# A change to a kernel

A Trainium2 kernel in raw Bass. Each change is traced through the code before it is run; then its result is given, and at the end why.

## The inputs

From the reference program:

~~~python
D_MODEL = 1024
BATCH = 1
SEQ = 256
DEPTH = 2
BLOCK = 128
EPS = 1e-6
ROPE_BASE = 10000.0
MLA_HEADS = 8
MLA_NOPE = 64
MLA_ROPE = 32
MLA_V = 64
MLA_Q_RANK = 384
MLA_KV_RANK = 256
RET_HEADS = 8
RET_DK = 64
RET_DV = 128
SWA_HEADS = 16
SWA_KV_HEADS = 2
SWA_DIM = 64
WINDOW = 128
SB_HEADS = 8
SB_DIM = 64
D_FF = 3584
N_EXPERTS = 8
TOP_K = 2
MOE_BLOCK = 256
AB_SPLITS = (MLA_Q_RANK, MLA_KV_RANK, MLA_ROPE, RET_HEADS * RET_DK, RET_HEADS * RET_DK, RET_HEADS * RET_DV, RET_HEADS * RET_DV)
AB_IN = sum(AB_SPLITS)
AB_MIX = MLA_HEADS * MLA_V + RET_HEADS * RET_DV
CD_SPLITS = (SWA_HEADS * SWA_DIM, SWA_KV_HEADS * SWA_DIM, SWA_KV_HEADS * SWA_DIM, SB_HEADS * SB_DIM, SB_HEADS * SB_DIM, SB_HEADS * SB_DIM)
CD_IN = sum(CD_SPLITS)
CD_MIX = SWA_HEADS * SWA_DIM + SB_HEADS * SB_DIM
kernel_name = "hybrid_mla_retention_swa_stickbreak_moe"
_drawn_inputs = setup_inputs
def setup_inputs(seed: int = 0) -> dict:
    key = jax.random.key(seed)
    ks = iter(jax.random.split(key, 32))
    NE = (DEPTH + 1) // 2
    NO = DEPTH // 2
    def w(shape, fan_in):
        return jax.random.normal(next(ks), shape, jnp.float32) * (fan_in ** -0.5)
    def gain(shape):
        return 1.0 + 0.02 * jax.random.normal(next(ks), shape, jnp.float32)
    return {
        'x': jax.random.normal(next(ks), (BATCH, SEQ, D_MODEL), jnp.float32),
        'ab_norm': gain((NE, D_MODEL)),
        'ab_w_in': w((NE, D_MODEL, AB_IN), D_MODEL),
        'mla_q_norm': gain((NE, MLA_Q_RANK)),
        'mla_w_uq': w((NE, MLA_Q_RANK, MLA_HEADS * (MLA_NOPE + MLA_ROPE)), MLA_Q_RANK),
        'mla_kv_norm': gain((NE, MLA_KV_RANK)),
        'mla_w_ukv': w((NE, MLA_KV_RANK, MLA_HEADS * (MLA_NOPE + MLA_V)), MLA_KV_RANK),
        'ret_gn': gain((NE, RET_HEADS * RET_DV)),
        'ab_w_out': w((NE, AB_MIX, D_MODEL), AB_MIX),
        'ffn_norm': gain((NE, D_MODEL)),
        'ffn_w_gate': w((NE, D_MODEL, D_FF), D_MODEL),
        'ffn_w_up': w((NE, D_MODEL, D_FF), D_MODEL),
        'ffn_w_down': w((NE, D_FF, D_MODEL), D_FF),
        'cd_norm': gain((NO, D_MODEL)),
        'cd_w_in': w((NO, D_MODEL, CD_IN), D_MODEL),
        'swa_sinks': 0.5 * jax.random.normal(next(ks), (NO, SWA_HEADS), jnp.float32),
        'cd_w_out': w((NO, CD_MIX, D_MODEL), CD_MIX),
        'moe_norm': gain((NO, D_MODEL)),
        'moe_router': w((NO, D_MODEL, N_EXPERTS), D_MODEL),
        'moe_w_gate': w((NO, N_EXPERTS, D_MODEL, D_FF), D_MODEL),
        'moe_w_up': w((NO, N_EXPERTS, D_MODEL, D_FF), D_MODEL),
        'moe_w_down': w((NO, N_EXPERTS, D_FF, D_MODEL), D_FF),
        'final_norm': gain((D_MODEL,)),
    }
def setup_inputs(seed=0):
    import zlib
    import numpy as np
    out = dict(_drawn_inputs(seed))
    spreads = {}
    factors = {'mla_q_norm': 8.0,
     'mla_kv_norm': 3.275,
     'ret_gn': 3.955,
     'cd_norm': 3.147,
     'swa_sinks': 26.665,
     'final_norm': 7.989,
     'ffn_norm': 3.0,
     'moe_norm': 4.513}
    for name, (base, spread) in spreads.items():
        noise = np.random.default_rng([zlib.crc32(name.encode()), seed]).standard_normal(out[name].shape)
        drawn = base * np.exp(spread * noise) if base else spread * noise
        out[name] = __import__('jax').numpy.asarray(drawn.astype(out[name].dtype))
    for name, factor in factors.items():
        out[name] = (out[name] * factor).astype(out[name].dtype)
    return out
~~~

## The kernel

This version passes the check below. Parts that the changes do not touch are left out, as marked.

~~~python
from contextlib import ExitStack
import concourse.bass as bass
from concourse import mybir
F32 = mybir.dt.float32
F32R = mybir.dt.float32r
I32 = mybir.dt.int32
ALU = mybir.AluOpType
ACT = mybir.ActivationFunctionType
AX = mybir.AxisListType.X
P = 128
TB = 2
D = 1024
KD = D // P
EPS = 1e-6
MASKED = -1e30
Q_RANK, KV_RANK, ROPE = 384, 256, 32
RET_H, RET_DK, RET_DV = 8, 64, 128
# ... lines 18 to 22 left out
C_SK, C_SV, C_BQ, C_BK, C_BV = 1024, 1152, 1280, 1792, 2304
SB_H = 8
MIX = 1536
KM = MIX // P
FF = 3584
FC = 512
NFC = FF // FC
NE = 8
CAP = 128
IN_CH = 8
UNIT = 1024
NBUF = 4
SLOT = 2048
SLOT_BYTES = SLOT * 4
U_AB_IN = 0
U_AB_OUT = U_AB_IN + 4 * IN_CH
U_FFN = U_AB_OUT + KM
U_CD_IN = U_FFN + 12 * NFC
U_CD_OUT = U_CD_IN + 4 * IN_CH
U_MOE = U_CD_OUT + KM
MOE_SLOTS = 14
# ... lines 44 to 48 left out
CONST_WIDTHS = dict(
    ident=128, incl=128, negones=128, ones=128, before=128, strict=128, iota=256, cos_m=64, sin_m=64,
    cos_r=128, sin_r=128, causal=384, dist=384, sb_neg=384, lower8=64, g_ab=8, g_lat=5, g_mix=12,
    g_ffn=8, g_cd=8, g_one=12, g_moe=8, sinks=16, eps=1)
# ... lines 53 to 57 left out
def trunk(nc, x, consts, decay_t, ab_w_in, w_uq, w_ukv, ab_w_out, f_gate, f_up, f_down,
          cd_w_in, cd_w_out, router, m_gate, m_up, m_down, moe_gain, final_gain, out):
    with ExitStack() as ctx:
# ... lines 61 to 63 left out
        H_AT, XN_AT, XT_AT, SPLIT_AT = 0, 8192, 16384, 32768
        RING_AT = SPLIT_AT + 32768
        CONST_BYTES = 4 * NCONST
        CONST_OFF = RING_AT + 7 * SLOT_BYTES
        ARENA = CONST_OFF + (CONST_BYTES + 63) // 64 * 64 + 1024
# ... lines 69 to 72 left out
        xn = place("xn", [P, TB, D], at=XN_AT)
        xT_hi = place("xT_hi", [P, KD, 256], F32R, at=XT_AT)
        xT_lo = place("xT_lo", [P, KD, 256], F32R, at=XT_AT + 8192)
        xT32 = place("xT32", [P, KD, 256], at=XT_AT)
        w_hi = place("w_hi", [P, NBUF, UNIT], F32R, at=SPLIT_AT)
        w_lo = place("w_lo", [P, NBUF, UNIT], F32R, at=SPLIT_AT + 16384)
        ring = [place(f"ring{s}", [P, SLOT], at=RING_AT + s * SLOT_BYTES) for s in range(7)]
# ... lines 80 to 82 left out
        def const(name, a=0, b=None):
            o = CONST_AT[name]
            return cst[:, o + a:o + (CONST_WIDTHS[name] if b is None else b)]
# ... lines 86 to 102 left out
        mixT_hi = place("mixT_hi", [P, KM, 256], F32R, at=ARENA)
        mixT_lo = place("mixT_lo", [P, KM, 256], F32R, at=XT_AT)
# ... lines 105 to 118 left out
        g_moe_row = place("g_moe_row", [P, D], at=XT_AT + 12288)
# ... lines 120 to 127 left out
        ss, rms, rstd = small[:, 0:2], small[:, 2:4], small[:, 4:6]
# ... lines 129 to 131 left out
        pb = [ctx.enter_context(nc.psum_tensor(f"bank{i}", [P, 512], F32))[:, :] for i in range(8)]
        def sem(name):
            return ctx.enter_context(nc.semaphore(name))
        slot_full = [sem(f"slot_full{s}") for s in range(MOE_SLOTS)]
        hi_ready, split_ready, unit_used = (sem(n) for n in ("hi_ready", "split_ready", "unit_used"))
        dve_step, act_step = sem("dve_step"), sem("act_step")
        consts_in, x_in, decay_in, router_in, gain_in, g_moe_in, rows_scaled, out_done = (
            sem(n) for n in ("consts_in", "x_in", "decay_in", "router_in", "gain_in", "g_moe_in", "rows_scaled",
                             "out_done"))
        sq_done, rms_done, rstd_done, xn_done, xT_banked, xT_hi_done, xT_done, h_done = (
            sem(n) for n in ("sq_done", "rms_done", "rstd_done", "xn_done", "xT_banked", "xT_hi_done",
                             "xT_done", "h_done"))
        proj_done = sem("proj_done")
        mix_done, mixT_banked, mixT_hi_done, mixT_done, outp_banked = (
            sem(n) for n in ("mix_done", "mixT_banked", "mixT_hi_done", "mixT_done", "outp_banked"))
# ... lines 147 to 182 left out
        vs, as_ = Steps(dve_step), Steps(act_step)
        def f32(ap):
            return ap.bitcast(F32)
# ... lines 186 to 193 left out
        def hi_unit(act, src, buf, width, full, unit):
            act.wait_ge(*full)
            act.wait_ge(unit_used, unit + 1)
            nc.scalar.activation(w_hi[:, buf, 0:width], src, ACT.Copy).then_inc(hi_ready, 1)
        def lo_unit(dve, src, buf, width, unit):
            dve.wait_ge(hi_ready, unit + 1)
            nc.vector.tensor_tensor(w_lo[:, buf, 0:width], src, f32(w_hi[:, buf, 0:width]),
                                    ALU.subtract).then_inc(split_ready, 1)
        class InProj:
            def __init__(self, layer, w, cols, dst, unit0, loads0):
                self.layer, self.cols, self.dst, self.unit0 = layer, cols, dst, unit0
                self.width = cols // IN_CH
                self.w = w[0].rearrange("(h k p) (i n) -> p h k i n", p=P, k=4, n=2 * self.width)
# ... lines 207 to 214 stand in the diff
                            (slot_full[s], 16 * (self.loads0 + i + 1)), self.unit0 + 8 * i + 4 * jj + u)
            def evac(self, act, i, jj):
                act.wait_ge(unit_used, self.unit0 + 8 * i + 4 * jj + 4 + NBUF)
# ... lines 218 to 227 stand in the diff
                    self.hi(act, i + 1, 0)
                    self.evac(act, i, 1)
                n = IN_CH // 2 - 1
# ... lines 231 to 243 stand in the diff
                    for jj in range(2):
# ... lines 245 to 250 stand in the diff
                                    t = slice(tb * P, tb * P + P)
                                    ins = mm3(pb[2 * jj + tb][:, 0:w], xT_hi[:, k, t], xT_lo[:, k, t],
                                              w_hi[:, u, kk * w:kk * w + w], w_lo[:, u, kk * w:kk * w + w],
                                              k == 0, k == KD - 1)
                            ins.then_inc(unit_used, 1)
            def load(self, sp, i, jj, half):
                dst = ring[2 * jj + half][:, 0:4 * self.width].rearrange("p (k n) -> p k n", k=4)
                src = self.w[:, half, :, bass.ds(i, 1), jj * self.width:(jj + 1) * self.width].rearrange(
                    "p k a n -> p (k a) n")
                sp.dma_start(dst, src).then_inc(slot_full[2 * jj + half], 16)
            def loads_rest(self, sp):
                with sp.Fori(1, IN_CH // 2) as i:
                    for jj in range(2):
                        for half in range(2):
                            sp.wait_ge(split_ready, self.unit0 + 8 * i - 8 + 4 * jj + 2 * half + 2)
# ... lines 266 to 323 stand in the diff
                        t = slice(tb * P, tb * P + P)
                        w = slice(n * 512, n * 512 + 512)
# ... lines 326 to 359 stand in the diff
                self.heads, self.first, self.q, self.k, self.v = heads, first, q, k, v
                self.bias, self.coef, self.sinks, self.out_at = bias, coef, sinks, out_at
            def scores(self, pe, i):
                n = self.first + i
# ... lines 364 to 369 left out
            def turn(self, pe, i):
                n = self.first + i
                pe.wait_ge(exp_done, 2 * n + 2)
                if n >= len(self.turn_banks):
                    pe.wait_ge(pT_done, n + 1 - len(self.turn_banks))
                for b in range(3):
                    ins = nc.tensor.transpose(pb[self.turn_banks[i % len(self.turn_banks)]][:, b * P:b * P + P],
                                              p_sb[i % 2][:, b * P:b * P + P], const("ident"))
                ins.then_inc(pT_banked, 1)
            def values(self, pe, i):
                pe.wait_ge(pT_done, self.first + i + 1)
# ... lines 381 to 416 left out
            def act_step(self, act, i):
# ... lines 418 to 426 left out
                if 1 <= i <= self.heads and not self.turned_by_dve(i - 1):
                    self.turned_ready(act, i - 1)
                    nc.scalar.activation(pT_sb[(i - 1) % 2], self.turned_bank(i - 1), ACT.Copy).then_inc(pT_done, 1)
            def turned_by_dve(self, i):
                return self is swa and i % 4 in DVE_TURNS
            def turned_bank(self, i):
                return pb[self.turn_banks[i % len(self.turn_banks)]][:, 0:384]
            def turned_ready(self, eng, i):
                n = self.first + i
                eng.wait_ge(pT_banked, n + 1)
                if n >= 2:
# ... lines 438 to 444 stand in the diff
                      lambda i, t: kvh[:, t, i * 128 + NOPE:i * 128 + 128], const("causal"), lambda i: 1.0, None, (2, 7),
                      lambda i: (pb[3][:, i * 64:i * 64 + 64], pb[4][:, i * 64:i * 64 + 64]))
        swa = Softmax(SWA_H, MLA_H, lambda i: cT[half_rows(i), i // 2, :],
                      lambda i: cT[half_rows(i), 8 + i // 8, :],
# ... lines 449 to 451 left out
        def l0_act(act):
            act.wait_ge(proj_done, IN_CH + 2)
# ... lines 454 to 459 left out
            nc.scalar.activation(rs4[:, 0:2], ss4[:, 0:2], ACT.Sqrt, bias=const("eps"),
                                 scale=1.0 / Q_RANK).then_inc(lat_rms, 1)
            nc.scalar.activation(rs4[:, 2:4], ss4[:, 2:4], ACT.Sqrt, bias=const("eps"),
                                 scale=1.0 / KV_RANK).then_inc(lat_rms, 1)
# ... lines 464 to 509 left out
        def l0_dve(dve):
# ... lines 511 to 513 left out
            for tb in range(TB):
                nc.vector.tensor_scalar(proj[:, tb, 0:Q_RANK], proj[:, tb, 0:Q_RANK], ri4[:, tb:tb + 1], None,
                                        ALU.mult).then_inc(lat_scaled, 1)
                nc.vector.tensor_scalar(proj[:, tb, A_KV:A_KR], proj[:, tb, A_KV:A_KR], ri4[:, 2 + tb:3 + tb],
                                        None, ALU.mult).then_inc(lat_scaled, 1)
            dve.wait_ge(unit_used, U_AB_OUT + NBUF)
# ... lines 520 to 560 left out
            for tb in range(TB):
                nc.vector.tensor_tensor(mix[:, tb, 0:512].rearrange("p (h d) -> p h d", d=64),
                                        pb[3 + tb].rearrange("p (h d) -> p h d", d=64),
                                        bc(r2[:, :, tb], 64, 2), ALU.mult).then_inc(mla_out, 1)
            dve.wait_ge(decay_in, 16)
            for i in range(RET_H):
# ... lines 567 to 569 left out
                nc.vector.tensor_tensor(s_sb[i % 2][:, 0:256], pb[i % 2][:, 0:256], decay[:, i, :],
                                        ALU.mult).then_inc(ret_decayed, 1)
                nc.vector.tensor_tensor(s_sb[i % 2][:, 256:384], pb[i % 2][:, 256:384], decay[:, i, 0:P],
                                        ALU.mult).then_inc(ret_decayed, 1)
# ... lines 574 to 596 left out
        def l0_pe(pe):
# ... lines 598 to 605 left out
            for nh in range(2):
                pe.wait_ge(slot_full[4 + nh], 16)
# ... lines 608 to 612 left out
            pe.wait_ge(slot_full[6], 16)
# ... lines 614 to 670 left out
        def l1_act(act):
            for r in range(0, 9, 2):
                act.wait_ge(cT_banked, r + 1)
                nc.scalar.activation(cT[:, 2 * r:2 * r + 2, :].rearrange("p b t -> p (b t)"), pb[r % 8], ACT.Copy,
                                     scale=0.125 if r in (0, 2, 6) else 1.0).then_inc(cT_act, 1)
# ... lines 676 to 690 left out
            def quad_out(bank, m, col, done):
                nc.scalar.activation(mix1[:, :, col + 256 * m:col + 256 * m + 256],
                                     bank.rearrange("p (b c) -> p b c", b=TB), ACT.Copy).then_inc(done, 1)
# ... lines 694 to 710 left out
        def l1_dve(dve):
            dve.wait_ge(proj_done, 2 * IN_CH + 2)
# ... lines 713 to 724 left out
            def softplus(i):
# ... lines 726 to 733 left out
                nc.vector.tensor_tensor(v, v, bc(const("before"), 2), ALU.mult).then_inc(sp_done, 1)
            def masked(i):
# ... lines 736 to 738 left out
                nc.vector.tensor_tensor(sb_buf[2][i % 3], pb[Z_BANKS[i % 2]][:, 0:384], const("sb_neg"),
                                        ALU.add).then_inc(t_done, 1)
            n2 = 2 * SWA_H
            for i in range(2 * SB_H + 2):
# ... lines 743 to 747 left out
                if i == SWA_H:
                    dve.wait_ge(nm_done, MLA_H + SWA_H)
                    nc.vector.tensor_tensor(snk[:, 0:n2].rearrange("p (h t) -> p h t", t=TB),
                                            bc(const("sinks"), TB, 2),
                                            nm[:, 0:n2].rearrange("p (h t) -> p h t", t=TB),
                                            ALU.add).then_inc(sink_in, 1)
# ... lines 754 to 764 left out
        def l1_pe(pe):
            pe.wait_ge(proj_done, 2 * IN_CH + 2)
            pe.wait_ge(kdup_done, 2)
            for r in range(9):
                if r == 8:
                    pe.wait_ge(cT_act, 1)
                for kk in range(2):
                    b = 2 * r + kk
                    for tb in range(TB):
                        if b < 8:
                            src = proj1[:, tb, b * P:b * P + P]
                        elif b < 10:
                            src = kdup[:, tb, (b - 8) * P:(b - 8) * P + P]
                        else:
                            src = proj1[:, tb, C_BQ + (b - 10) * P:C_BQ + (b - 10) * P + P]
# ... lines 780 to 829 left out
        def f_load(sp, kind, c, half):
            s = F_SLOT[kind] + half
            if kind == "d":
                dst = ring[s].rearrange("p (k n) -> p k n", k=2)
                src = f_down[0, bass.ds(c * FC + half * 256, 256), :].rearrange("(k p) n -> p k n", p=P)
            else:
                dst = ring[s].rearrange("p (k n) -> p k n", k=4)
# ... lines 837 to 854 stand in the diff
                        w = slice(kk * 512 + j * P, kk * 512 + j * P + P)
                        ins = mm3(pb[b0 + j // 2][:, (j % 2) * 256:(j % 2) * 256 + 256], w_hi[:, u, w],
                                  w_lo[:, u, w], xT_hi[:, k, :], xT_lo[:, k, :], k == 0 and j % 2 == 0,
                                  k == KD - 1, skip_group_check=True)
                ins.then_inc(unit_used, 1)
        def f_down_pe(pe, first, start, stop):
            for t in range(4):
                pe.wait_ge(split_ready, first + t + 1)
# ... lines 863 to 868 left out
        def f_silu_act(act, c, g_end):
            act.wait_ge(unit_used, g_end + NBUF)
# ... lines 871 to 874 left out
        def f_round(act, c):
            act.wait_ge(f_prod, 2 * c + 2)
            nc.scalar.activation(fT_hi, fg, ACT.Copy).then_inc(f_hi_done, 1)
        def f_prod_dve(dve, c, u_end):
            dve.wait_ge(unit_used, u_end + NBUF)
            for b in range(2):
                dve.wait_ge(f_silu, 2 * c + b + 1)
                v = fg[:, 2 * b:2 * b + 2, :].rearrange("p j t -> p (j t)")
                nc.vector.tensor_tensor(v, v, pb[2 + b], ALU.mult).then_inc(f_prod, 1)
        def f_rest(dve, c):
# ... lines 885 to 891 stand in the diff
                f_hi(act, "g", c, f_unit("g", c))
                f_round(act, c - 1)
                f_hi(act, "d", c - 1, f_unit("d", c - 1))
                f_silu_act(act, c, f_unit("g", c) + 4)
                f_hi(act, "u", c, f_unit("u", c))
# ... lines 897 to 903 stand in the diff
                f_prod_dve(dve, c - 1, f_unit("g", c))
                f_rest(dve, c - 1)
                f_lo(dve, "d", f_unit("d", c - 1))
                f_lo(dve, "u", f_unit("u", c))
# ... lines 908 to 920 stand in the diff
                pe.wait_ge(f_silu, 2 * c)
                f_gate_up(pe, "g", c, f_unit("g", c))
                pe.wait_ge(f_lo_done, 2 * c + 2)
# ... lines 924 to 943 left out
        def m_load(sp, m, e):
            kind, c, half = plan[m]
            s = m_slot[m]
            if kind == "d":
                dst = ring[s].rearrange("p (k n) -> p k n", k=2)
                src = m_down[0, bass.ds(e, 1), c * FC + half * 256:c * FC + half * 256 + 256, :].rearrange(
                    "e (k p) n -> p (e k) n", p=P)
            else:
                dst = ring[s].rearrange("p (k n) -> p k n", k=4)
                w = m_gate if kind == "g" else m_up
                src = w[0, bass.ds(e, 1), half * 512:half * 512 + 512, c * FC:c * FC + FC].rearrange(
                    "e (k p) n -> p (e k) n", p=P)
            sp.dma_start(dst, src).then_inc(slot_full[s], 16)
# ... lines 957 to 963 left out
        def moe_sp(sp, part):
            n, q0 = len(plan), NE * part
# ... lines 966 to 976 left out
        def m_hi(act, item, q, units=slice(0, 4)):
            for m, u, n, buf in m_units(item)[units]:
                hi_unit(act, m_src(m, u), buf, UNIT, m_loaded(m, q), UPE * q + (U_MOE + n))
        def m_lo(dve, item, q, units=slice(0, 4)):
            for m, u, n, buf in m_units(item)[units]:
                lo_unit(dve, m_src(m, u), buf, UNIT, UPE * q + (U_MOE + n))
        def gather_act(act, r, q):
            act.wait_ge(gather_banked, 2 * q + (r + 1))
            nc.scalar.activation(xe_hi[:, 4 * r:4 * r + 4, :].rearrange("p k t -> p (k t)"), pb[2 + r],
                                 ACT.Copy).then_inc(gather_hi, 1)
        def gather_dve(dve, r, q):
            dve.wait_ge(gather_hi, 2 * q + (r + 1))
            nc.vector.tensor_tensor(xe_lo[:, 4 * r:4 * r + 4, :].rearrange("p k t -> p (k t)"), pb[2 + r],
                                    f32(xe_hi[:, 4 * r:4 * r + 4, :].rearrange("p k t -> p (k t)")),
                                    ALU.subtract).then_inc(gathered, 1)
# ... lines 992 to 998 left out
        def prepare(dve, e, part):
            for tb in range(TB):
# ... lines 1001 to 1004 left out
                nc.vector.tensor_scalar(pick_g[:, tb, :], places, place_of, gate[:, e_, tb], ALU.is_equal,
                                        ALU.mult).then_inc(prep_done, 1)
        LAST = NFC - 1
        def moe_act(act, part):
# ... lines 1009 to 1012 left out
            def turned(c, q):
                act.wait_ge(h_banked, 7 * q + (c + 2))
                nc.scalar.activation(hT_hi.rearrange("p j t -> p (j t)"), pb[6], ACT.Copy).then_inc(hT_done, 1)
# ... lines 1016 to 1021 left out
            def expert(e, q, last):
                for c in range(1, NFC):
# ... lines 1024 to 1026 left out
                    if c == 1:
                        act.wait_ge(pgt_banked, q + 1)
                        nc.scalar.activation(pick_gT.rearrange("p b t -> p (b t)"), pb[7][:, 0:256],
                                             ACT.Copy).then_inc(pgt_done, 1)
# ... lines 1031 to 1039 left out
                    gather_act(act, r, q + 1)
                m_hi(act, ("g", 0), q + 1, slice(0, 3))
                outputs(q)
                m_hi(act, ("g", 0), q + 1, slice(3, 4))
# ... lines 1044 to 1052 stand in the diff
                expert(e, e + q0, False)
            expert(NE - 1, q0 + NE - 1, True)
        def moe_dve(dve, part):
            def product(c, q):
                dve.wait_ge(*m_used("u", c, q))
                dve.wait_ge(e_silu, 7 * q + (c + 1))
                nc.vector.tensor_tensor(eh[c % 2], eh[c % 2], pb[2 * (c % 2) + 1], ALU.mult).then_inc(e_prod, 1)
            def rest(c, q):
                dve.wait_ge(hT_done, 7 * q + (c + 1))
                nc.vector.tensor_tensor(hT_lo.rearrange("p j t -> p (j t)"), pb[6],
                                        f32(hT_hi.rearrange("p j t -> p (j t)")),
                                        ALU.subtract).then_inc(hT_lo_done, 1)
            def add(q):
                for s in range(4):
                    tb, w = s // 2, slice((s % 2) * 512, (s % 2) * 512 + 512)
                    dve.wait_ge(sc_banked, 4 * q + (s + 1))
                    nc.vector.tensor_tensor(h[:, tb, w], h[:, tb, w], pb[SC_BANKS[s]], ALU.add).then_inc(sc_done, 1)
            def expert(e, q, last):
# ... lines 1071 to 1087 left out
                m_lo(dve, ("d", LAST), q, slice(3, 4))
                if not last:
                    for r in range(2):
                        gather_dve(dve, r, q + 1)
                    m_lo(dve, ("g", 0), q + 1)
                    m_lo(dve, ("u", 0), q + 1)
# ... lines 1094 to 1102 stand in the diff
            expert(NE - 1, q0 + NE - 1, True)
            dve.wait_ge(sc_done, 4 * (q0 + NE) + 4)
        def moe_pe(pe, part):
            def gate_up(kind, c, q):
                bank = pb[2 * (c % 2) + (kind == "u")]
                for m, u, n, buf in m_units((kind, c)):
# ... lines 1109 to 1115 left out
            def turn(c, q):
                pe.wait_ge(e_prod, 7 * q + (c + 2))
                if c:
                    pe.wait_ge(hT_lo_done, 7 * q + c)
                for j in range(4):
                    ins = nc.tensor.transpose(pb[6][:, j * P:j * P + P], eh[c % 2][:, j * P:j * P + P],
                                              const("ident"))
                ins.then_inc(h_banked, 1)
# ... lines 1124 to 1167 left out
            def first(q):
# ... lines 1169 to 1171 left out
            q0 = NE * part
            pe.wait_ge(rows_scaled, TB)
            pe.wait_ge(prep_done, 4 * q0 + 4)
            pe.wait_ge(sc_done, 4 * q0 + 4)
# ... lines 1176 to 1182 left out
        lg, gt, eq, rank, sel = (rt[:, a:b] for a, b in ((36, 52), (64, 192), (192, 320), (320, 336), (336, 352)))
# ... lines 1184 to 1186 left out
        def route_pe(pe):
            pe.wait_ge(router_in, 16)
            pe.wait_ge(xT_hi_done, 4 * KD)
# ... lines 1190 to 1195 left out
            s0, s1 = sel[:, 0:NE], sel[:, NE:2 * NE]
            nc.tensor.matmul(pb[5][:, 0:8], const("strict"), s0, start=True, stop=True)
            nc.tensor.matmul(pb[5][:, 8:16], const("ones"), s0, start=True, stop=False)
            nc.tensor.matmul(pb[5][:, 8:16], const("strict"), s1, start=False, stop=True)
# ... lines 1200 to 1210 stand in the diff
                g3 = gt[:, 64 * tb:64 * tb + 64].rearrange("p (j i) -> p j i", i=NE)
                e3 = eq[:, 64 * tb:64 * tb + 64].rearrange("p (j i) -> p j i", i=NE)
                vs(nc.vector.tensor_tensor(g3, bc(l, NE, 1), bc(l, NE, 2), ALU.is_gt))
                vs(nc.vector.tensor_tensor(e3, bc(l, NE, 1), bc(l, NE, 2), ALU.is_equal))
            vs(nc.vector.tensor_reduce(lmax, lg.rearrange("p (t e) -> p t e", e=NE), AX, ALU.max))
            vs.settle()
            for tb in range(TB):
                e2 = eq[:, 64 * tb:64 * tb + 64]
                vs(nc.vector.tensor_tensor(e2, e2, const("lower8"), ALU.mult))
                nc.vector.tensor_scalar(shf[:, tb * NE:tb * NE + NE], lg[:, tb * NE:tb * NE + NE],
                                        lmax[:, tb:tb + 1], None, ALU.subtract).then_inc(shifted, 1)
            vs.settle()
            vs(nc.vector.tensor_tensor(gt, gt, eq, ALU.add))
            vs.settle()
            vs(nc.vector.tensor_reduce(rank, gt.rearrange("p (j i) -> p j i", i=NE), AX, ALU.add))
            vs.settle()
# ... lines 1227 to 1233 stand in the diff
            vs.settle()
            vs(nc.vector.tensor_reduce(den, num.rearrange("p (t e) -> p t e", e=NE), AX, ALU.add))
            vs.settle()
            vs(nc.vector.reciprocal(rden, den))
# ... lines 1238 to 1255 left out
        def _(sp):
            sp.dma_start(h, x[0].rearrange("(b p) d -> p b d", p=P)).then_inc(x_in, 16)
            sp.dma_start(cst, consts).then_inc(consts_in, 16)
# ... lines 1259 to 1265 left out
            sp.dma_start(ring[6].rearrange("p (k n) -> p k n", k=2),
                         w_ukv[0].rearrange("(k p) n -> p k n", p=P)).then_inc(slot_full[6], 16)
# ... lines 1268 to 1277 left out
            sp.wait_ge(unit_used, U_AB_OUT + NBUF)
# ... lines 1279 to 1282 left out
            for kind, i0 in (("g", 0), ("u", 2)):
                for half in range(2):
                    sp.wait_ge(split_ready, U_AB_OUT + 2 * (i0 + half) + 2)
# ... lines 1286 to 1291 left out
            with sp.Fori(2, NFC) as c:
                for kind in "gdu":
                    cc = c - 1 if kind == "d" else c
                    for half in range(2):
                        sp.wait_ge(split_ready, f_unit(kind, cc - 1) + (2 * half + 2))
# ... lines 1297 to 1300 left out
            for jj, kind in enumerate("gu"):
                for half in range(2):
                    sp.wait_ge(split_ready, f_unit(kind, NFC - 1) + 2 * half + 2)
# ... lines 1304 to 1312 left out
            sp.wait_ge(mixT_done, 2 * KM)
            sp.dma_start(g_moe_row, moe_gain).then_inc(g_moe_in, 16)
            sp.dma_start(fgain, final_gain).then_inc(gain_in, 16)
            for m in range(MOE_SLOTS):
                s = m_slot[m]
                if s < 7:
                    last = {4: 2, 5: 4, 6: 6, 0: 8, 1: 10, 2: 12}.get(s, 0)
                    sp.wait_ge(split_ready, U_CD_OUT + last)
# ... lines 1321 to 1343 stand in the diff
            act.wait_ge(moe_done, 1)
            for tb in range(TB):
                nc.scalar.activation(xn[:, tb, :], h[:, tb, :], ACT.Square,
                                     accum_out=ss[:, tb:tb + 1]).then_inc(sq_done, 1)
            act.wait_ge(sq_done, 10)
            nc.scalar.activation(rms, ss, ACT.Sqrt, bias=const("eps"), scale=1.0 / D).then_inc(rms_done, 1)
        @block.tensor
        def _(pe):
# ... lines 1352 to 1365 stand in the diff
            norm_pe(pe, 3)
            route_pe(pe)
            moe_pe(pe, 0)
            overflow(pe, moe_pe)
        @block.vector
        def _(dve):
            vs.eng = dve
            dve.sem_inc(f_lo_done, 2)
            dve.sem_inc(e_prod, 1)
            dve.sem_inc(sc_done, 4)
            dve.sem_inc(y_done, 1)
# ... lines 1377 to 1393 stand in the diff
            dve.wait_ge(gain_in, 16)
            dve.sem_inc(moe_done, 1)
            dve.wait_ge(rms_done, 5)
            nc.vector.reciprocal(rstd, rms).then_inc(rstd_done, 1)
            dve.wait_ge(rstd_done, 5)
            for tb in range(TB):
                nc.vector.scalar_tensor_tensor(out=xn[:, tb, :], in0=h[:, tb, :], scalar=rstd[:, tb:tb + 1],
                                               in1=fgain, op0=ALU.mult, op1=ALU.mult).then_inc(xn_done, 1)
def shape_tables(np):
# ... lines 1403 to 1433 left out
    lg = np.log1p(-(2.0 ** (-5.0 - np.arange(RET_H))))
# ... lines 1435 to 1467 left out
~~~

## The check

Each version is built for the chip and then run in the instruction-level simulator with its race detector on. The run must end, and the outputs must be finite and agree with the reference within bounds. A version can fail by a data race, a semaphore race, a deadlock, NaN or inf, wrong values, a read of memory that it has not written, or a refusal by the build. The simulator fills memory that was never written with NaN and refuses most reads of bytes that still belong to an earlier tile. The race detector takes semaphore waits and drains, with what follows from them, as order. Queue order serves between TensorE's matmuls and transposes, except in the row-tile case below; on another engine it does not order a compute instruction's write after an earlier compute instruction's read, whatever the distance. It also counts as data races, when nothing orders them, two engines on one PSUM bank and 32-partition quadrant, reads included; two matmuls from different row tiles of one tiling mode into one bank and quadrant; and two Pool instructions in which different Q7 cores both read or both write the same 16 partitions, the cores being counted from each operand's start partition. A wait on an engine's compute instruction covers its earlier compute instructions. Most reads of SBUF or PSUM bytes last written under another tensor's name are refused, padding included.

## Change 1, to the kernel above

~~~diff
--- before.py
+++ after.py
@@ -207,8 +207,8 @@
                 self.loads0 = loads0
             def view(self, ap):
                 return ap[:, 0:4 * self.width]
-            def hi(self, act, i, jj):
-                for u in range(4):
+            def hi(self, act, i, jj, units=range(4)):
+                for u in units:
                     s = 2 * jj + u // 2
                     src = ring[s][:, (u % 2) * 2 * self.width:(u % 2 + 1) * 2 * self.width]
                     hi_unit(act, src, u, 2 * self.width,
@@ -218,10 +218,12 @@
                 for tb in range(TB):
                     ins = nc.scalar.activation(
                         self.dst[:, tb, bass.ds(i * (2 * self.width) + jj * self.width, self.width)],
-                        pb[2 * jj + tb][:, 0:self.width], ACT.Copy)
+                        pb[2 * jj + tb][:, 0:self.width], ACT.Copy, scale=rstd[:, tb:tb + 1])
                 ins.then_inc(proj_done, 1)
             def act(self, act):
-                self.hi(act, 0, 0)
+                self.hi(act, 0, 0, [3])
+                sums_of_squares(act, 2 * self.layer, False)
+                act.wait_ge(rstd_done, 2 * self.layer + 1)
                 with act.Fori(0, IN_CH // 2 - 1) as i:
                     self.hi(act, i, 1)
                     self.evac(act, i, 0)
@@ -231,13 +233,18 @@
                 self.hi(act, n, 1)
                 self.evac(act, n, 0)
                 self.evac(act, n, 1)
+            def lo(self, dve, i, jj, units=range(4)):
+                for u in units:
+                    s = 2 * jj + u // 2
+                    src = ring[s][:, (u % 2) * 2 * self.width:(u % 2 + 1) * 2 * self.width]
+                    lo_unit(dve, src, u, 2 * self.width, self.unit0 + 8 * i + 4 * jj + u)
             def dve(self, dve):
-                with dve.Fori(0, IN_CH // 2) as i:
+                self.lo(dve, 0, 0, [3])
+                inverse_rms(dve, 2 * self.layer)
+                self.lo(dve, 0, 1)
+                with dve.Fori(1, IN_CH // 2) as i:
                     for jj in range(2):
-                        for u in range(4):
-                            s = 2 * jj + u // 2
-                            src = ring[s][:, (u % 2) * 2 * self.width:(u % 2 + 1) * 2 * self.width]
-                            lo_unit(dve, src, u, 2 * self.width, self.unit0 + 8 * i + 4 * jj + u)
+                        self.lo(dve, i, jj)
             def pe(self, pe):
                 w = self.width
                 with pe.Fori(0, IN_CH // 2) as i:
@@ -245,6 +252,8 @@
                         pe.wait_ge(proj_done, IN_CH * self.layer + 2 * i + jj + 1)
                         for u in range(4):
                             pe.wait_ge(split_ready, self.unit0 + 8 * i + 4 * jj + u + 1)
+                            if jj == 0:
+                                pe.wait_ge(xT_done, 2 * KD * self.layer + 2 * u + 2)
                             for kk in range(2):
                                 k = 2 * u + kk
                                 for tb in range(TB):
@@ -266,58 +275,63 @@
                             self.load(sp, i, jj, half)
         ab = InProj(0, ab_w_in, AB_IN, proj, U_AB_IN, 0)
         cd = InProj(1, cd_w_in, CD_IN, proj1, U_CD_IN, 12)
-        def norm_act(act, use, gain, dst):
-            if use:
-                act.wait_ge(h_done, 4 * use)
-            else:
-                act.wait_ge(x_in, 16)
-                act.wait_ge(consts_in, 16)
-            for tb in range(TB):
+        def sums_of_squares(act, use, by_block):
+            for tb in range(TB):
+                if use and by_block:
+                    act.wait_ge(h_done, 4 * use - 2 + 2 * tb)
                 nc.scalar.activation(xn[:, tb, :], h[:, tb, :], ACT.Square,
                                      accum_out=ss[:, tb:tb + 1]).then_inc(sq_done, 1)
             act.wait_ge(sq_done, 2 * use + 2)
             nc.scalar.activation(rms, ss, ACT.Sqrt, bias=const("eps"), scale=1.0 / D).then_inc(rms_done, 1)
-            for k in range(KD):
-                act.wait_ge(xT_banked, 4 * use + k // 2 + 1)
-                nc.scalar.activation(dst[:, k, :], pb[k // 2][:, (k % 2) * 256:(k % 2) * 256 + 256], ACT.Copy,
-                                     scale=const(gain, k, k + 1)).then_inc(xT_hi_done, 1)
-        def norm_dve(dve, use, gain, split=True):
+        def inverse_rms(dve, use):
             dve.wait_ge(rms_done, use + 1)
             nc.vector.reciprocal(rstd, rms).then_inc(rstd_done, 1)
-            dve.wait_ge(rstd_done, use + 1)
-            for tb in range(TB):
-                nc.vector.tensor_scalar(xn[:, tb, :], h[:, tb, :], rstd[:, tb:tb + 1], None,
-                                        ALU.mult).then_inc(xn_done, 1)
-            if split:
-                for k in range(KD):
-                    dve.wait_ge(xT_hi_done, KD * use + (k // 2) * 2 + 2)
-                    nc.vector.scalar_tensor_tensor(
-                        out=xT_lo[:, k, :], in0=pb[k // 2][:, (k % 2) * 256:(k % 2) * 256 + 256],
-                        scalar=const(gain, k, k + 1), in1=f32(xT_hi[:, k, :]), op0=ALU.mult,
-                        op1=ALU.subtract).then_inc(xT_done, 1)
+        def turned_act(act, use, gain, dst, tiles=range(KD)):
+            for k in tiles:
+                act.wait_ge(xT_banked, 4 * use + k // 2 + 1)
+                nc.scalar.activation(dst[:, k, :], norm_bank(use, k), ACT.Copy,
+                                     scale=const(gain, k, k + 1)).then_inc(xT_hi_done, 1)
+        def turned_dve(dve, use, gain):
+            for k in range(KD):
+                dve.wait_ge(xT_hi_done, KD * use + (k // 2) * 2 + 2)
+                nc.vector.scalar_tensor_tensor(
+                    out=xT_lo[:, k, :], in0=norm_bank(use, k), scalar=const(gain, k, k + 1),
+                    in1=f32(xT_hi[:, k, :]), op0=ALU.mult, op1=ALU.subtract).then_inc(xT_done, 1)
+        def norm_bank(use, k):
+            return pb[((2, 3, 4, 6) if use == 2 else (4, 5, 6, 7))[k // 2]][:, (k % 2) * 256:(k % 2) * 256 + 256]
         def norm_pe(pe, use):
-            pe.wait_ge(xn_done, 2 * use + 2)
-            for b in range(4):
+            if use == 0:
+                pe.wait_ge(x_in, 16)
+                pe.wait_ge(consts_in, 16)
+            for k in range(KD):
+                if use == 1 and k == 0:
+                    pe.wait_ge(xn_done, 2)
+                if use >= 2 and k % 4 == 0:
+                    pe.wait_ge(h_done, 4 * use - 2 + k // 2)
+                for tb in range(TB):
+                    src = xn if use == 1 else h
+                    ins = nc.tensor.transpose(norm_bank(use, k)[:, tb * P:tb * P + P],
+                                              src[:, tb, k * P:k * P + P], const("ident"))
+                if k % 2:
+                    ins.then_inc(xT_banked, 1)
+        MIX_BANKS = (4, 6, 7, 5, 4, 6)
+        def mix_pe(pe, layer, src):
+            def turn(b):
                 for kk in range(2):
                     for tb in range(TB):
                         k = 2 * b + kk
-                        ins = nc.tensor.transpose(pb[b][:, kk * 256 + tb * P:kk * 256 + tb * P + P],
-                                                  xn[:, tb, k * P:k * P + P], const("ident"))
-                ins.then_inc(xT_banked, 1)
-        def mix_pe(pe, layer, src):
+                        ins = nc.tensor.transpose(
+                            pb[MIX_BANKS[b]][:, kk * 256 + tb * P:kk * 256 + tb * P + P],
+                            src[:, tb, k * P:k * P + P], const("ident"))
+                ins.then_inc(mixT_banked, 1)
             pe.wait_ge(mix_done, layer + 1)
-            for b in range(6):
-                if layer and b == 4:
+            for b in range(4):
+                if layer and b == 3:
                     pe.wait_ge(sb_out, 2)
-                for kk in range(2):
-                    for tb in range(TB):
-                        k = 2 * b + kk
-                        ins = nc.tensor.transpose(pb[b][:, kk * 256 + tb * P:kk * 256 + tb * P + P],
-                                                  src[:, tb, k * P:k * P + P], const("ident"))
-                ins.then_inc(mixT_banked, 1)
-            pe.wait_ge(mixT_done, KM * layer + KM)
+                turn(b)
             unit0 = U_CD_OUT if layer else U_AB_OUT
             for k in range(KM):
+                pe.wait_ge(mixT_done, KM * layer + k + 1)
                 pe.wait_ge(split_ready, unit0 + k + 1)
                 for tb in range(TB):
                     for n in range(2):
@@ -326,34 +340,51 @@
                         ins = mm3(pb[2 * tb + n], mixT_hi[:, k, t], mixT_lo[:, k, t],
                                   w_hi[:, k % NBUF, w], w_lo[:, k % NBUF, w], k == 0, k == KM - 1)
                 ins.then_inc(unit_used, 1)
+                if k in (1, 3):
+                    turn(4 + k // 2)
         OUT_SLOTS = {0: [0, 1, 2, 3, 4, 5], 1: [4, 5, 6, 0, 1, 2]}
         OUT_BEFORE = {0: [4, 4, 4, 4, 1, 1], 1: [9, 9, 1, 16, 16, 16]}
+        def out_src(layer, k):
+            return ring[OUT_SLOTS[layer][k // 2]][:, (k % 2) * UNIT:(k % 2 + 1) * UNIT]
         def mix_act(act, layer, gain):
-            for k in range(KM):
-                act.wait_ge(mixT_banked, 6 * layer + k // 2 + 1)
-                nc.scalar.activation(mixT_hi[:, k, :], pb[k // 2][:, (k % 2) * 256:(k % 2) * 256 + 256], ACT.Copy,
-                                     scale=const(gain, k, k + 1)).then_inc(mixT_hi_done, 1)
+            def out_hi(k):
+                s, before = OUT_SLOTS[layer][k // 2], OUT_BEFORE[layer][k // 2]
+                hi_unit(act, out_src(layer, k), k % NBUF, UNIT, (slot_full[s], 16 * (before + 1)),
+                        (U_CD_OUT if layer else U_AB_OUT) + k)
+            out_hi(0)
+            out_hi(1)
+            for b in range(6):
+                act.wait_ge(mixT_banked, 6 * layer + b + 1)
+                for k in (2 * b, 2 * b + 1):
+                    nc.scalar.activation(mixT_hi[:, k, :], pb[MIX_BANKS[b]][:, (k % 2) * 256:(k % 2) * 256 + 256],
+                                         ACT.Copy, scale=const(gain, k, k + 1)).then_inc(mixT_hi_done, 1)
+                if b < 5:
+                    out_hi(2 * b + 2)
+                    out_hi(2 * b + 3)
+        def mix_dve(dve, layer, gain, before_sums):
             unit0 = U_CD_OUT if layer else U_AB_OUT
-            for k in range(KM):
-                s, before = OUT_SLOTS[layer][k // 2], OUT_BEFORE[layer][k // 2]
-                hi_unit(act, ring[s][:, (k % 2) * UNIT:(k % 2 + 1) * UNIT], k % NBUF, UNIT,
-                        (slot_full[s], 16 * (before + 1)), unit0 + k)
-        def mix_dve(dve, layer, gain):
-            for k in range(KM):
-                dve.wait_ge(mixT_hi_done, KM * layer + (k // 2) * 2 + 2)
-                nc.vector.scalar_tensor_tensor(
-                    out=mixT_lo[:, k, :], in0=pb[k // 2][:, (k % 2) * 256:(k % 2) * 256 + 256],
-                    scalar=const(gain, k, k + 1), in1=f32(mixT_hi[:, k, :]), op0=ALU.mult,
-                    op1=ALU.subtract).then_inc(mixT_done, 1)
-            unit0 = U_CD_OUT if layer else U_AB_OUT
-            for k in range(KM):
-                s = OUT_SLOTS[layer][k // 2]
-                lo_unit(dve, ring[s][:, (k % 2) * UNIT:(k % 2 + 1) * UNIT], k % NBUF, UNIT, unit0 + k)
+            def out_lo(k):
+                lo_unit(dve, out_src(layer, k), k % NBUF, UNIT, unit0 + k)
+            out_lo(0)
+            out_lo(1)
+            for b in range(6):
+                dve.wait_ge(mixT_hi_done, KM * layer + 2 * b + 2)
+                for k in (2 * b, 2 * b + 1):
+                    nc.vector.scalar_tensor_tensor(
+                        out=mixT_lo[:, k, :], in0=pb[MIX_BANKS[b]][:, (k % 2) * 256:(k % 2) * 256 + 256],
+                        scalar=const(gain, k, k + 1), in1=f32(mixT_hi[:, k, :]), op0=ALU.mult,
+                        op1=ALU.subtract).then_inc(mixT_done, 1)
+                if b < 5:
+                    out_lo(2 * b + 2)
+                    out_lo(2 * b + 3)
+            before_sums()
             dve.wait_ge(unit_used, unit0 + KM + NBUF)
-            for tb in range(TB):
-                for n in range(2):
-                    w = slice(n * 512, n * 512 + 512)
-                    nc.vector.tensor_tensor(h[:, tb, w], h[:, tb, w], pb[2 * tb + n], ALU.add).then_inc(h_done, 1)
+            add_to_h([0, 1, 2, 3], layer == 0)
+        def add_to_h(banks, by_block):
+            order = [(tb, n) for tb in range(TB) for n in range(2)]
+            for tb, n in order if by_block else sorted(order, key=lambda o: o[1]):
+                w = slice(n * 512, n * 512 + 512)
+                nc.vector.tensor_tensor(h[:, tb, w], h[:, tb, w], pb[banks[2 * tb + n]], ALU.add).then_inc(h_done, 1)
         class Softmax:
             def __init__(self, heads, first, q, k, v, bias, coef, sinks, turn_banks, out_at):
                 self.turn_banks = turn_banks
@@ -438,7 +469,7 @@
                     eng.wait_ge(pv_done, n - 1)
         def quad_at(bank, i):
             return tuple(bank[:, tb * 256 + (i % 4) * 64:tb * 256 + (i % 4) * 64 + 64] for tb in range(TB))
-        DVE_TURNS = (0, 1, 2, 3)
+        DVE_TURNS = (0, 2)
         def half_rows(i):
             return slice((i % 2) * 64, (i % 2) * 64 + 64)
         mla = Softmax(MLA_H, 0, lambda i: qT[0:MLA_D, i, :], lambda i: kT[0:MLA_D, i, :],
@@ -837,18 +868,20 @@
                 w = f_gate if kind == "g" else f_up
                 src = w[0, half * 512:half * 512 + 512, bass.ds(c * FC, FC)].rearrange("(k p) n -> p k n", p=P)
             sp.dma_start(dst, src).then_inc(slot_full[s], 16)
-        def f_hi(act, kind, c, first):
-            for u in range(4):
+        def f_hi(act, kind, c, first, units=range(4)):
+            for u in units:
                 s = F_SLOT[kind] + u // 2
                 hi_unit(act, f_src(kind, u // 2, u % 2), u, UNIT, (slot_full[s], 16 * (F_BEFORE[kind] + c + 1)),
                         first + u)
-        def f_lo(dve, kind, first):
-            for u in range(4):
+        def f_lo(dve, kind, first, units=range(4)):
+            for u in units:
                 lo_unit(dve, f_src(kind, u // 2, u % 2), u, UNIT, first + u)
         def f_gate_up(pe, kind, c, first):
             b0 = 0 if kind == "g" else 2
             for u in range(4):
                 pe.wait_ge(split_ready, first + u + 1)
+                if kind == "g":
+                    pe.wait_ge(xT_done, KD + 2 * u + 2)
                 for kk in range(2):
                     k = 2 * u + kk
                     for j in range(4):
@@ -885,7 +918,7 @@
             dve.wait_ge(f_hi_done, c + 1)
             nc.vector.tensor_tensor(fT_lo, fg, f32(fT_hi), ALU.subtract).then_inc(f_lo_done, 2)
         def ffn_act(act):
-            f_hi(act, "g", 0, U_FFN)
+            f_hi(act, "g", 0, U_FFN, [3])
             f_hi(act, "u", 0, U_FFN + 4)
             f_silu_act(act, 0, U_FFN + 4)
             with act.Fori(1, NFC) as c:
@@ -897,7 +930,7 @@
             f_round(act, NFC - 1)
             f_hi(act, "d", NFC - 1, U_FFN + 8 + 12 * (NFC - 1))
         def ffn_dve(dve):
-            f_lo(dve, "g", U_FFN)
+            f_lo(dve, "g", U_FFN, [3])
             f_lo(dve, "u", U_FFN + 4)
             with dve.Fori(1, NFC) as c:
                 f_lo(dve, "g", f_unit("g", c))
@@ -908,13 +941,10 @@
             f_prod_dve(dve, NFC - 1, U_FFN + 8 + 12 * (NFC - 1))
             f_rest(dve, NFC - 1)
             f_lo(dve, "d", U_FFN + 8 + 12 * (NFC - 1))
+            cd.lo(dve, 0, 0, range(3))
             dve.wait_ge(unit_used, U_CD_IN + NBUF)
-            for tb in range(TB):
-                for n in range(2):
-                    w = slice(n * 512, n * 512 + 512)
-                    nc.vector.tensor_tensor(h[:, tb, w], h[:, tb, w], pb[4 + 2 * tb + n], ALU.add).then_inc(h_done, 1)
+            add_to_h([4, 5, 6, 7], False)
         def ffn_pe(pe):
-            pe.wait_ge(xT_done, 2 * KD)
             f_gate_up(pe, "g", 0, U_FFN)
             f_gate_up(pe, "u", 0, U_FFN + 4)
             def middle(c, start):
@@ -1044,9 +1074,10 @@
                 m_hi(act, ("u", 0), q + 1)
                 silu_(0, q + 1)
             q0 = NE * part
+            if part:
+                m_hi(act, ("g", 0), q0)
             for r in range(2):
                 gather_act(act, r, q0)
-            m_hi(act, ("g", 0), q0)
             m_hi(act, ("u", 0), q0)
             silu_(0, q0)
             with act.Fori(0, NE - 1) as e:
@@ -1094,9 +1125,10 @@
                 add(q)
             q0 = NE * part
             prepare(dve, 0, part)
+            if part:
+                m_lo(dve, ("g", 0), q0)
             for r in range(2):
                 gather_dve(dve, r, q0)
-            m_lo(dve, ("g", 0), q0)
             m_lo(dve, ("u", 0), q0)
             with dve.Fori(0, NE - 1) as e:
                 expert(e, e + q0, False)
@@ -1200,11 +1232,22 @@
             nc.tensor.matmul(pb[5][:, 16:24], const("ones"), s0, start=True, stop=False)
             nc.tensor.matmul(pb[5][:, 16:24], const("ones"), s1, start=False, stop=True).then_inc(pos_banked, 1)
         def route_act(act):
+            sums_of_squares(act, 3, False)
+            m_hi(act, ("g", 0), 0)
             act.wait_ge(shifted, 2)
             nc.scalar.activation(ex, shf, ACT.Exp).then_inc(exp_logits, 1)
         def route_dve(dve):
+            for k in range(4, KD):
+                dve.wait_ge(xT_banked, 12 + k // 2 + 1)
+                nc.vector.tensor_scalar(xT32[:, k, :], norm_bank(3, k), const("g_moe", k, k + 1), None,
+                                        ALU.mult).then_inc(xT_hi_done, 1)
+            inverse_rms(dve, 3)
+            m_lo(dve, ("g", 0), 0)
+            dve.wait_ge(rstd_done, 4)
             dve.wait_ge(logits_banked, 1)
-            vs(nc.vector.tensor_copy(lg, pb[4][:, 0:16]))
+            for tb in range(TB):
+                vs(nc.vector.tensor_scalar(lg[:, tb * NE:tb * NE + NE], pb[4][:, tb * NE:tb * NE + NE],
+                                           rstd[:, tb:tb + 1], None, ALU.mult))
             vs.settle()
             for tb in range(TB):
                 l = lg[:, tb * NE:tb * NE + NE]
@@ -1227,7 +1270,8 @@
             nc.vector.tensor_scalar(sel, rank, 2.0, None, ALU.is_lt).then_inc(sel_done, 1)
             dve.wait_ge(g_moe_in, 16)
             for tb in range(TB):
-                nc.vector.tensor_tensor(xn[:, tb, :], xn[:, tb, :], g_moe_row, ALU.mult).then_inc(rows_scaled, 1)
+                nc.vector.scalar_tensor_tensor(out=xn[:, tb, :], in0=h[:, tb, :], scalar=rstd[:, tb:tb + 1],
+                                               in1=g_moe_row, op0=ALU.mult, op1=ALU.mult).then_inc(rows_scaled, 1)
             dve.wait_ge(sel_done, 1)
             dve.wait_ge(exp_logits, 1)
             vs(nc.vector.tensor_tensor(num, ex, sel, ALU.mult))
@@ -1321,23 +1365,29 @@
                 m_load(sp, m, 0)
             moe_sp(sp, 0)
             overflow(sp, moe_sp)
-            sp.wait_ge(xn_done, 10)
+            sp.wait_ge(xn_done, 4)
             sp.dma_start(out[0].rearrange("(b p) d -> p b d", p=P), xn).then_inc(out_done, 16)
             sp.wait_ge(out_done, 16)
         @block.scalar
         def _(act):
             as_.eng = act
-            norm_act(act, 0, "g_ab", xT_hi)
+            act.wait_ge(x_in, 16)
+            act.wait_ge(consts_in, 16)
+            turned_act(act, 0, "g_ab", xT_hi)
+            ab.hi(act, 0, 0, range(3))
             ab.act(act)
             l0_act(act)
             mix_act(act, 0, "g_mix")
-            norm_act(act, 1, "g_ffn", xT_hi)
+            f_hi(act, "g", 0, U_FFN, range(3))
+            sums_of_squares(act, 1, True)
+            turned_act(act, 1, "g_ffn", xT_hi)
             ffn_act(act)
-            norm_act(act, 2, "g_cd", xT_hi)
+            cd.hi(act, 0, 0, range(3))
+            turned_act(act, 2, "g_cd", xT_hi)
             cd.act(act)
             l1_act(act)
             mix_act(act, 1, "g_one")
-            norm_act(act, 3, "g_moe", xT32)
+            turned_act(act, 3, "g_moe", xT32, range(4))
             route_act(act)
             moe_act(act, 0)
             overflow(act, moe_act)
@@ -1352,14 +1402,12 @@
             pe.sem_inc(unit_used, NBUF)
             pe.sem_inc(h_banked, 1)
             norm_pe(pe, 0)
-            pe.wait_ge(xT_done, KD)
             ab.pe(pe)
             l0_pe(pe)
             mix_pe(pe, 0, mix)
             norm_pe(pe, 1)
             ffn_pe(pe)
             norm_pe(pe, 2)
-            pe.wait_ge(xT_done, 3 * KD)
             cd.pe(pe)
             l1_pe(pe)
             mix_pe(pe, 1, mix1)
@@ -1377,17 +1425,22 @@
             dve.sem_inc(proj_done, 2)
             dve.wait_ge(x_in, 16)
             dve.wait_ge(consts_in, 16)
-            norm_dve(dve, 0, "g_ab")
+            turned_dve(dve, 0, "g_ab")
+            ab.lo(dve, 0, 0, range(3))
             ab.dve(dve)
             l0_dve(dve)
-            mix_dve(dve, 0, "g_mix")
-            norm_dve(dve, 1, "g_ffn")
+            mix_dve(dve, 0, "g_mix", lambda: f_lo(dve, "g", U_FFN, range(3)))
+            inverse_rms(dve, 1)
+            dve.wait_ge(rstd_done, 2)
+            for tb in range(TB):
+                nc.vector.tensor_scalar(xn[:, tb, :], h[:, tb, :], rstd[:, tb:tb + 1], None,
+                                        ALU.mult).then_inc(xn_done, 1)
+            turned_dve(dve, 1, "g_ffn")
             ffn_dve(dve)
-            norm_dve(dve, 2, "g_cd")
+            turned_dve(dve, 2, "g_cd")
             cd.dve(dve)
             l1_dve(dve)
-            mix_dve(dve, 1, "g_one")
-            norm_dve(dve, 3, "g_moe", split=False)
+            mix_dve(dve, 1, "g_one", lambda: None)
             route_dve(dve)
             moe_dve(dve, 0)
             overflow(dve, moe_dve)
~~~

### Trace

1. Hunks in order.
- `hi`, `act`, `lo`, `dve` in InProj take `units`; `evac` scales by `rstd`; sums of squares move inside `act`, `inverse_rms` inside `dve`.
- InProj `pe` waits on `xT_done` per unit when `jj == 0`.
- The norm is split into `sums_of_squares`, `inverse_rms`, `turned_act`, `turned_dve`, `norm_bank`. PE transposes `h` (or `xn` for use 1) into banks 4-7, or 2,3,4,6 for use 2.
- `mix_pe` uses `MIX_BANKS` and outputs to banks 0-3, interleaved; `mix_act` and `mix_dve` likewise. `add_to_h` may go by column half.
- `DVE_TURNS` becomes `(0, 2)`.
- `f_hi`, `f_lo` take units; `f_gate_up` waits on `xT_done`; the FFN end adds `cd.lo`.
- MoE gate item 0 of part 0 moves into the routing functions; the router scales logits by `rstd`, and `rows_scaled` comes from `h`.
- Engine bodies follow; the final `xn_done` wait becomes 4.

2. Unit order, layer 0. ACT issues `ab.hi(act, 0, 0, range(3))`, then `[3]`, then `hi(0,1)` in the Fori, so `hi_ready` rises 1, 2, 3, 4, 5 and so on. DVE does `lo` 0-2, 3, then `lo(0,1)`, then i=1 to 3. These are the same 32 units in the same order. Unit 4 waits for `unit_used` 5, which is the initial 4 plus unit 0. No unit is lost or doubled.

3. Does the wait for `rstd` hang layer 0? ACT runs hi 3, the Squares, the Sqrt, then waits for `rstd_done` 1. DVE needs `hi_ready` 4 for lo 3, then `rms_done` 1, then the reciprocal. Neither needs a later ACT instruction. For layer 1 the use is 2 and the wait is 3, and `inverse_rms(dve, 2)` is the third increment. The chain is acyclic.

4. `xT_done` counts. Layer 0 waits 2, 4, 6, 8. FFN waits `KD + 2*u + 2` = 10 to 16. Layer 1 waits 18 to 24. Uses 0, 1, 2 give eight each. Counts agree.

5. Do the projection banks meet the norm banks? For use 2 the norm occupies 2, 3, 4, 6. `cd.pe` with jj=0 writes 0 and 1; jj=1 writes 2 and 3, but the jj=0 unit 3 waited for `xT_done` 24, after the last DVE read, and DVE itself waited for `xT_hi_done`. Use 0 has banks 4-7 against 0-3. Bank reuse is ordered.

6. `add_to_h` order. By block: (0,0),(0,1),(1,0),(1,1). Otherwise: (0,0),(1,0),(0,1),(1,1). With the second order, the second `h_done` of a group covers columns 0 to 511 of both blocks only, and the fourth covers the rest. In `norm_pe`, use 2 waits 6 at k=0 and 8 at k=4; use 3 waits 10 at k=0 and 12 at k=4. Tiles k=0 to 3 lie in columns 0 to 511, so PE reads finished data. After count 6 the FFN banks 5 and 7 are still being read, while PE writes banks 2 and 3. PE's reads of `h` are covered.

7. Does every Square of `h` come after all adds?
- Use 0: ACT waits for `x_in`, and nothing has changed `h`.
- Use 1: `by_block` is True with waits 2 and 4, and layer 0 adds by block. Covered.
- Use 2: `by_block` is False, so no wait is emitted. ACT did `turned_act(act, 2, ...)` over all eight tiles, whose last wait is `xT_banked` 8 + 3 + 1 = 12. PE increments it to 12 after k=7, behind its wait for `h_done` 8. Covered through PE.
- Use 3: `turned_act(act, 3, "g_moe", xT32, range(4))` has waits `4 * use + k // 2 + 1` = 13, 13, 14, 14. PE makes 14 after k=3. Up to there its only wait was `h_done` 10, at k=0; the wait for 12 comes at k=4, afterwards.

8. Following use 3 onward. `route_act` begins with `sums_of_squares(act, 3, False)`. The guard `if use and by_block` is False, so the first instruction is `activation(xn[:, 0, :], h[:, 0, :], ACT.Square, ...)`, reading all 1024 columns. On DVE, `mix_dve(dve, 1, ...)` ends in `add_to_h([0, 1, 2, 3], False)`. The third add writes `h[:, 0, 512:1024]` (count 11), and the fourth `h[:, 1, 512:1024]` (count 12). Nothing orders the third add before the first Square, or the fourth before the second.

9. Could another wait close it? Between the last `turned_act` copy and the Square ACT has no wait. `mix_act` waits on `mixT_banked`, `slot_full` and `unit_used`, the last at most unit 11 + 1, none of them signalled by these adds. `xT_hi_done` is awaited by PE, not ACT. `m_hi` comes after the Squares. All of `turned_act`, `norm_pe`, `add_to_h`, `sums_of_squares` and the head of `route_act` are printed, so no omitted line intervenes. The engines are independent, and the Trainium skill's architecture page says they synchronize only through semaphores. The read of `h` by ACT is unordered against DVE's write.

10. Remaining places, briefly.
- `xT_hi_done` for use 3 comes from ACT (4) and DVE (4); PE waits for the full 32, which needs all of them.
- `MIX_BANKS`: turn 4 reuses bank 4 after `mixT_done` for k=1, turn 5 reuses bank 6 after k=3; both earlier readers are done. Whether banks 4, 6, 7 are free at `mix_done` in layer 1 lies in omitted lines.
- `DVE_TURNS = (0, 2)` makes ACT and DVE both increment `pT_done`. With one turn bank for `swa`, `turn` waits for the previous copy and the increments are ordered; with two it depends on PE's order. Its banks are in omitted lines, so this stays open.
- The last `xn_done` wait of 4: use 1 gives 2 and the end gives 2. Correct.
- `rstd` as an ACT `[P,1]` scale and as a DVE scalar is legal in SBUF.

11. Weighing. The unordered read of `h` columns 512 to 1023 by the use-3 Squares follows from printed lines alone and exists on every schedule for a detector that takes semaphore waits and drains, with what follows from them, as order. The possible `pT_done` ambiguity rests on unseen lines. No build refusal or hang was found on the way. The forecast is a data race on `h` between VectorE's last adds and ScalarE's Square before routing.

Verdict before the run: it fails with a data race (chance of passing: 5 in 100).

### Result

The version failed with a data race.

~~~text
RaceCondition: Single-core race (core 0)
READ(h_49) without proper synchronization with prior op WRITE(h_49) which is DVE instruction #504, but this READ is only synchronized with DVE instructions through #503.
Prior Instruction I-9777 : DVE TensorTensor out=[dt.float32@h_49_set+512:[[2048, 128], [1, 512]]] in=[dt.float32@h_49_set+512:[[2048, 128], [1, 512]], dt.float32@bank1_set:[[512, 128], [1, 512]]] op=AluOpType.add  update:S[h_done]++1
Current Instruction I-1931 : ACT Activation out=[dt.float32@xn_50_set:[[2048, 128], [1, 1024]], dt.float32@small_71_set:[[256, 128], [1, 1]]] in=[dt.float32@h_49_set:[[2048, 128], [1, 1024]], 0, 1, 0] func=ActivationFunctionType.Square  update:S[sq_done]++1
~~~

## Trying a fix

Steps 7 to 9 found it: I-9777 is the add on `bank1` at `h` column 512, the third of `add_to_h([0, 1, 2, 3], False)`; I-1931 is the first use-3 Square. A repair needs `h_done` 12 first; `by_block=True` would start at 10, before both right halves.

~~~diff
--- before.py
+++ after.py
@@ -1233,4 +1233,5 @@
             nc.tensor.matmul(pb[5][:, 16:24], const("ones"), s1, start=False, stop=True).then_inc(pos_banked, 1)
         def route_act(act):
+            act.wait_ge(h_done, 12)
             sums_of_squares(act, 3, False)
             m_hi(act, ("g", 0), 0)
~~~

Three groups of four adds bring `h_done` to 12, so both Squares follow every add. The adds need only units that ScalarE has already rounded, so the wait closes no cycle. The other uses are ordered by `x_in`, by block waits or through `xT_banked`. What remains is a hidden second fault, in the early MoE gate units or in the shared `pT_done` increments, whose order rests on omitted lines. These seem less likely than a pass. Chance of passing: 83 in 100.

The patched version passed the check.

The run confirms that the race on `h` is gone and that nothing else was reported; the patched version was not run on a chip. The patch cures the fault. It gives up a little overlap: the block 0 Square needs only `h_done` 11. The guard in `sums_of_squares` could hold the wait instead. "The adds need only units that ScalarE has already rounded" leaves out that `unit_used` also needs VectorE's `lo_unit` and TensorE's matmuls. Neither of these needs a ScalarE instruction after the new wait, so the wait still closes no cycle.

## Why change 1 failed

Before the change, `norm_act` had `act.wait_ge(h_done, 4 * use)` ahead of every use's Squares but the first.

The deciding rule, from the skill page that the trace names, is that engines synchronize only through semaphores. A chip could therefore sum squares over a stale half of `h`; this was not tried on a chip.

The trace in hindsight. The forecast was right. Steps 6 to 9 decided it, and they hold.

One listing in step 1 is false, without effect on the verdict: in InProj only `hi` and `lo` take `units`, while `act` and `dve` pass `[3]` to them.

Step 10 left two doubts on omitted lines: banks 4, 6, 7 at `mix_done`, and `pT_done` under `DVE_TURNS = (0, 2)`. The patched version keeps both as they were and passed, so the check raised nothing against them.

To carry over. When adds are reordered so that a consumer can start on half the columns, find each reader of whole rows and count which add its last wait really covers, through every engine in between.
